# A change to a kernel

A Trainium2 kernel in raw Bass. Each change is traced through the code before it is run; then its result is given, and at the end why.

## The inputs

From the reference program:

~~~python
D_MODEL = 1024
BATCH = 1
SEQ = 512
DEPTH = 2
DEC_BATCH = 8
DEC_SEQ = 1
PAST_LEN = 2048
PAGE_SIZE = 128
N_A_LAYERS = DEPTH // 2
N_B_LAYERS = DEPTH - N_A_LAYERS
RMS_EPS = 1e-6
RW_HEAD = 64
RW_HEADS = D_MODEL // RW_HEAD
RW_DECAY_LORA = 64
RW_AAA_LORA = 64
RW_GATE_LORA = 128
RW_GN_EPS = 64e-5
N_HEADS = 16
HEAD_DIM = D_MODEL // N_HEADS
KV_HEADS = 4
GQA_R = N_HEADS // KV_HEADS
ATT_SCALE = HEAD_DIM ** -0.5
ROPE_DIMS = HEAD_DIM // 4
ROPE_THETA = 500000.0
N_KV_STREAMS = 6
CMP_BLOCK = 32
CMP_STRIDE = 16
CMP_HIDDEN = 2 * HEAD_DIM
SEL_BLOCK = 64
N_SEL = 16
N_LOCAL_BLOCKS = 2
FORCE_SCORE = 1.0e4
WINDOW = 512
WIN_Q_BLOCK = 128
SEL_Q_BLOCK = 16
N_GROUPS = 4
EXPERTS_PER_GROUP = 8
TOP_K_IN_GROUP = 2
D_EXPERT = 256
kernel_name = 'rwkv7_yoco_nsa_hmoe_step'
F32 = jnp.float32
~~~

The reference program's inputs, by name, type and shape:

~~~text
x_prompt: float32 [1, 512, 1024]
x_sample: float32 [8, 1, 1024]
state_wkv: float32 [1, 8, 16, 64, 64]
state_shift: float32 [1, 8, 1024]
cache_kv: float32 [160, 128, 4, 4, 64]
cache_win: float32 [8, 512, 2, 4, 64]
page_table: int32 [8, 16]
ln_mix: float32 [2, 1024]
ln_ffn: float32 [2, 1024]
ln_kv: float32 [1024]
ln_out: float32 [1024]
rw_mu: float32 [1, 6, 1024]
rw_wr: float32 [1, 1024, 1024]
rw_wk: float32 [1, 1024, 1024]
rw_wv: float32 [1, 1024, 1024]
rw_wo: float32 [1, 1024, 1024]
rw_w0: float32 [1, 1024]
rw_w1: float32 [1, 1024, 64]
rw_w2: float32 [1, 64, 1024]
rw_a0: float32 [1, 1024]
rw_a1: float32 [1, 1024, 64]
rw_a2: float32 [1, 64, 1024]
rw_g1: float32 [1, 1024, 128]
rw_g2: float32 [1, 128, 1024]
rw_kk: float32 [1, 1024]
rw_ka: float32 [1, 1024]
rw_rk: float32 [1, 16, 64]
rw_lnw: float32 [1, 1024]
rw_lnb: float32 [1, 1024]
w_kv: float32 [1024, 1536]
cmp_pe: float32 [2, 32, 64]
cmp_w1: float32 [2, 2048, 128]
cmp_b1: float32 [2, 128]
cmp_w2: float32 [2, 128, 64]
nsa_wqg: float32 [1, 1024, 1072]
nsa_wo: float32 [1, 1024, 1024]
moe_wrg: float32 [2, 1024, 4]
moe_brg: float32 [2, 4]
moe_wre: float32 [2, 1024, 32]
moe_bre: float32 [2, 32]
moe_wgate: float32 [2, 4, 8, 1024, 256]
moe_wup: float32 [2, 4, 8, 1024, 256]
moe_wdown: float32 [2, 4, 8, 256, 1024]
~~~

## The kernel

This version passes the check below. Parts that the changes do not touch are left out, as marked.

~~~python
from contextlib import ExitStack
import numpy as np
import concourse.bass as bass
from concourse import mybir
F32 = mybir.dt.float32
I32 = mybir.dt.int32
U32 = mybir.dt.uint32
BF16 = mybir.dt.bfloat16
ALU = mybir.AluOpType
ACT = mybir.ActivationFunctionType
AX = mybir.AxisListType
ds = bass.ds
P = 128
D = 1024
KT = D // P
TP = 512
NB = 8
NT = TP + NB
HALF = NT // 2
TT = TP // P
HD = 64
NH = 16
# ... lines 23 to 46 left out
GN_EPS = 64e-5
# ... lines 48 to 95 left out
    st = np.arange(NCMP_S)[:, None] * SUB
# ... lines 97 to 103 left out
    put("earlier", np.tile(e, (P, 1)))
# ... lines 105 to 123 left out
CCOL, CONSTS = build_constants()
NCONST = CONSTS.shape[1]
class Core:
    def __init__(self, nc, io):
        self.nc, self.io = nc, io
# ... lines 129 to 136 left out
        self.work = nc.alloc_sbuf_tensor("work", [P, 8320], F32)
        self.base = nc.alloc_sbuf_tensor("base_constants", [P, 384], F32)
        self.par = nc.alloc_sbuf_tensor("parameters", [P, 8 * len(PVEC)], F32)
        self.small = nc.alloc_sbuf_tensor("small", [P, 704], F32)
        self.z_state = nc.alloc_sbuf_tensor("z_state", [P, KT * HD], F32)
        psum = nc.alloc_psum_tensor("banks", [P, 8, 512], F32)
        self.psum = psum
        self.bank = [psum[:, b, :] for b in range(8)]
        self.pair = [psum[:, 2 * b:2 * b + 2, 0:NT // 2] for b in range(4)]
        self.ident, self.ones, self.headones = (self.base[:, 128 * n:128 * n + 128] for n in range(3))
        keep = nc.alloc_sbuf_tensor("keep", [P, 840], F32)
        self.gate = keep[:, 0:240].rearrange("p (n g) -> p n g", n=TT + 1)
# ... lines 149 to 167 left out
    def slot(self, n):
        return self.slots[:, n * KT * NT:(n + 1) * KT * NT].rearrange("p (k t) -> p k t", t=NT)
    def flat(self, n, count=1):
        return self.slots[:, n * KT * NT:(n + count) * KT * NT]
    def vec(self, name, k):
        c = 8 * PVEC.index(name) + k
        return self.par[:, c:c + 1]
# ... lines 175 to 179 left out
        self.nc, self.core, self.name = core.nc, core, name
    def __enter__(self):
        self.ctx, self.sems, self.last, self.starts = ExitStack(), [], self.core.last_sems, []
        return self
    def sem(self, name, start=0):
        self.sems.append(self.nc.alloc_semaphore(f"{name}_{self.name}"))
        if start:
            self.starts.append((self.sems[-1], start))
        return self.sems[-1]
    def block(self):
        self.nc.clear_and_free_semaphores(self.last)
        for sem, start in self.starts:
# ... lines 192 to 197 left out
        self.core.last_sems = self.sems
def warm_up(c, bank, count):
    for _ in range(count):
        c.nc.tensor.matmul(bank[:, 0:P], c.ones, c.ones, start=True, stop=True)
def load_parameters(c):
    nc, io = c.nc, c.io
    nv = len(PVEC) * 8
    rows = c.work[:, 0:256]
    src = [io["rw_mu"][0, n, :] for n in range(6)] + [
# ... lines 207 to 212 left out
        block = st.block()
        @block.sync
        def _(sp):
            sp.dma_start(c.base[:, :], io["consts"][:, 0:384]).then_inc(loaded, 16)
            sp.dma_start(c.pages, io["page_table"].rearrange("(a b) p -> a (b p)", a=1)).then_inc(tabled, 16)
            sp.wait_ge(cleared, 1)
            for n, v in enumerate(src):
                r, half = (8 * n) % P, (8 * n) // P
                sp.dma_start(rows[r:r + 8, half * P:half * P + P],
                             v.rearrange("(k p) -> k p", p=P)).then_inc(loaded, 16)
            sp.wait_ge(tabled, 16)
        @block.vector
        def _(dve):
            nc.vector.memset(rows, 0.0).then_inc(cleared, 1)
            dve.wait_ge(turned, 1)
            nc.vector.tensor_copy(c.par[:, 0:nv], c.bank[0][:, 0:nv])
        @block.tensor
        def _(pe):
            pe.wait_ge(loaded, 16 * (len(src) + 1))
            nc.tensor.transpose(c.bank[0][:, 0:P], rows[:, 0:P], c.ident)
            nc.tensor.transpose(c.bank[0][:, P:2 * P], rows[:, P:2 * P], c.ident).then_inc(turned, 1)
def load_tokens(c):
    nc, io = c.nc, c.io
# ... lines 236 to 238 left out
    with c.stage("tokens") as st:
        loaded, turned, moved = st.sem("rows_loaded"), st.sem("tile_in_psum"), st.sem("tile_moved")
        block = st.block()
        rows = [c.work[:, D * n:D * n + D] for n in range(len(tiles))]
        @block.sync
        def _(sp):
            for n, (src, _, _, m) in enumerate(tiles):
                sp.dma_start(rows[n][0:m, :], src).then_inc(loaded, 16)
# ... lines 247 to 257 left out
        def _(dve):
            for n, (_, dst, t0, m) in enumerate(tiles):
                dve.wait_ge(turned, n + 1)
                for a in range(2):
                    src = c.bank[2 * (n % 2) + a][:, :].rearrange("p (k t) -> p k t", t=P)
                    nc.vector.tensor_copy(dst[:, 4 * a:4 * a + 4, t0:t0 + m], src[:, :, 0:m]).then_inc(moved, 1)
def rms_norm(c, src, gain, dst, square):
    nc = c.nc
    rstd, root = c.work[:, 0:NT], c.work[:, NT:2 * NT]
    halves = lambda a: a.rearrange("p (s t) -> p s t", s=2)
    with c.stage("norm_" + gain) as st:
        squared = [st.sem(f"squares_ready{v}") for v in range(2)]
        summed, means, roots = st.sem("sums_in_psum"), st.sem("means_ready"), st.sem("roots_ready")
        block = st.block()
        @block.scalar
        def _(act):
            for k in range(0, KT, 2):
                nc.scalar.activation(square[:, k, :], src[:, k, :], ACT.Square).then_inc(squared[0], 1)
            act.wait_ge(means, 1)
            nc.scalar.activation(root, root, ACT.Sqrt).then_inc(roots, 1)
        @block.tensor
        def _(pe):
            for k in range(KT):
                pe.wait_ge(squared[k % 2], k // 2 + 1)
                for s in range(2):
                    last = nc.tensor.matmul(c.pair[0][:, s, :], c.ones, square[:, k, HALF * s:HALF * s + HALF],
                                            start=(k == 0), stop=(k == KT - 1))
            last.then_inc(summed, 1)
        @block.vector
        def _(dve):
# ... lines 288 to 290 left out
            nc.vector.tensor_scalar(halves(root), c.pair[0], 1.0 / D, EPS, ALU.mult, ALU.add).then_inc(means, 1)
            dve.wait_ge(roots, 1)
# ... lines 293 to 296 left out
def project(c, name, x, kt, weight, tiles, evacuate, engine, out_rows=P, beside=None, aside=None):
# ... lines 298 to 302 left out
    with c.stage(name) as st:
        ready = [st.sem(f"weight_ready{u}") for u in range(U)]
        done, free = st.sem("tiles_done"), st.sem("bank_free")
        block = st.block()
        @block.sync
        def _(sp):
            with sp.Fori(0, tiles // U) as i:
                for u in range(U):
                    sp.wait_ge(done, i * U + (u + 1))
                    sp.dma_start(ring[u], wv[:, :, ds((i * U + u) * out_rows, out_rows)]).then_inc(ready[u], 16)
        @block.tensor
        def _(pe):
            pe.sem_inc(done, U)
            warm_up(c, c.bank[7], 7)
            with pe.Fori(0, tiles // U) as i:
                for u in range(U):
                    pe.wait_ge(ready[u], i * 16 + 16)
                    pe.wait_ge(free, i * U + (u + 1))
# ... lines 321 to 328 left out
        def copies(eng):
            eng.sem_inc(free, U)
            with eng.Fori(0, tiles // U) as i:
                for u in range(U):
                    eng.wait_ge(done, i * U + (U + u + 1))
                    evacuate(eng, i * U + u, c.pair[u][0:out_rows]).then_inc(free, 1)
# ... lines 335 to 340 left out
def copy_to(c, dst, rows=P):
# ... lines 342 to 352 left out
        block = st.block()
        @block.vector
        def _(dve):
            body(dve)
# ... lines 357 to 360 left out
        block = st.block()
        @block.tensor
        def _(pe):
            for n, (a, b, _) in enumerate(stores):
                if n >= 2:
                    pe.wait_ge(moved, 2 * (n - 1))
                for k in range(KT):
                    last = nc.tensor.transpose(c.bank[2 * (n % 2) + k // 4][0:b - a, P * (k % 4):P * (k % 4) + P],
                                               src[:, k, a:b], c.ident)
                last.then_inc(turned, 1)
        @block.vector
        def _(dve):
            for n, (a, b, _) in enumerate(stores):
                dve.wait_ge(turned, n + 1)
                for k in range(2):
                    nc.vector.tensor_copy(c.work[0:b - a, D * n + 512 * k:D * n + 512 * k + 512],
                                          c.bank[2 * (n % 2) + k][0:b - a, :]).then_inc(moved, 1)
        @block.sync
        def _(sp):
            for n, (a, b, dst) in enumerate(stores):
                sp.wait_ge(moved, 2 * (n + 1))
                sp.dma_start(dst, c.work[0:b - a, D * n:D * n + D]).then_inc(stored, 16)
            sp.wait_ge(stored, 16 * len(stores))
def rwkv_inputs(c):
    nc, io = c.nc, c.io
# ... lines 386 to 389 left out
    halves = lambda x: x.rearrange("p (s t) -> p s t", s=2)
    span = lambda s: slice(HALF * s, HALF * s + HALF)
# ... lines 392 to 402 left out
    with c.stage("low_rank") as st:
# ... lines 404 to 408 left out
        block = st.block()
# ... lines 410 to 420 left out
        def _(pe):
            mm = nc.tensor.matmul
# ... lines 423 to 459 left out
        def _(act):
            go = nc.scalar.activation
            act.wait_ge(wa_first, 1)
            go(halves(hidden_wa[0:HD]), c.pair[0][0:HD], ACT.Tanh).then_inc(wa_hidden, 1)
            go(halves(hidden_wa[HD:P]), c.pair[0][HD:P], ACT.Copy).then_inc(wa_hidden, 1)
            for m in range(KT):
                x = 2 * ((m + 1) % 2)
                act.wait_ge(second_in, m + 1)
                go(halves(w[:, m, :]), c.pair[x], ACT.Sigmoid, bias=c.vec("w0", m)).then_inc(second_out, 1)
                go(halves(a[:, m, :]), c.pair[x + 1], ACT.Sigmoid, bias=c.vec("a0", m)).then_inc(second_out, 1)
            act.wait_ge(g_first, 1)
            go(halves(hidden_g), c.pair[2], ACT.Sigmoid).then_inc(g_hidden, 1)
            for m in range(KT):
                act.wait_ge(second_in, KT + m + 1)
                go(halves(g[:, m, :]), c.pair[m % 4], ACT.Copy).then_inc(second_out, 1)
# ... lines 475 to 497 left out
    bonus = c.work[:, 0:KT * NT].rearrange("p (k t) -> p k t", t=NT)
    square = [c.work[:, NT * n:NT * n + NT] for n in range(2)]
# ... lines 500 to 502 left out
    inverse = c.spare[0:NH, 0:NT]
    to_head = c.small[:, 576:606]
    of_head = [c.small[0:NH, 64:576], c.z_state[0:NH, :]]
# ... lines 506 to 509 left out
    with c.stage("rwkv_projections") as st:
        st.sems += tile_in
        constants_in = st.sem("constants_loaded")
        done, moved = st.sem("tiles_done"), st.sem("tiles_moved")
        squared, summed = st.sem("squares_ready"), st.sem("square_sums_in_psum")
        clamped, rooted, inverted = st.sem("sums_clamped"), st.sem("norms_ready"), st.sem("inverse_norms_ready")
        spread, keyed = st.sem("inverse_norms_in_psum"), st.sem("keys_scaled")
# ... lines 517 to 519 left out
        block = st.block()
        @block.sync
        def _(sp):
            table = lambda name, rows=P: io["consts"][0:rows, CCOL[name][0]:CCOL[name][1]]
            sp.dma_start(keep, table("keep")).then_inc(constants_in, 16)
            sp.dma_start(to_head, table("headsel")).then_inc(constants_in, 16)
            for n in range(2):
                sp.dma_start(of_head[n], table("headback", NH)[:, 512 * n:512 * n + 512]).then_inc(constants_in, 16)
# ... lines 528 to 531 left out
        def _(pool):
            c.copy_pages(pool, range(NB * NPG))
        @block.tensor
        def _(pe):
            mm = nc.tensor.matmul
# ... lines 537 to 546 left out
            def sum_squares(k):
                pe.wait_ge(squared, k + 1)
                for s in range(2):
                    last = mm(c.pair[2][0:NH, s, :], to_head[:, 14 - 2 * k:30 - 2 * k], square[k % 2][:, span(s)],
                              start=(k == 0), stop=(k == KT - 1))
                last.then_inc(summed, 1)
            def spread_inverse(k):
                pe.wait_ge(inverted, 1)
                if k >= 2:
                    pe.wait_ge(keyed, k - 1)
                for s in range(2):
                    last = mm(c.pair[3 - k % 2][:, s, :], of_head[k // 4][:, P * (k % 4):P * (k % 4) + P],
                              inverse[:, span(s)], start=True, stop=True)
                last.then_inc(spread, 1)
# ... lines 561 to 569 left out
            pe.wait_ge(constants_in, 64)
# ... lines 571 to 580 left out
        def _(act):
            out = [k_, r, v]
            def move(t):
                act.wait_ge(done, t + 1)
                nc.scalar.activation(halves(out[t // KT][:, t % KT, :]), c.pair[t % 2], ACT.Copy).then_inc(moved, 1)
            def growth(k):
                if k == 0:
                    act.wait_ge(squared, KT)
# ... lines 589 to 597 left out
            for m in range(KT):
                move(KT + m)
                if m == 0:
                    act.wait_ge(clamped, 1)
                    nc.scalar.activation(inverse, inverse, ACT.Sqrt).then_inc(rooted, 1)
# ... lines 603 to 606 left out
        def _(dve):
            tt, ts, stt = nc.vector.tensor_tensor, nc.vector.tensor_scalar, nc.vector.scalar_tensor_tensor
            dve.wait_ge(constants_in, 64)
            for k in range(KT):
                ts(w[:, k, :], w[:, k, :], NLOG, None, ALU.mult)
                ts(factor[k % 2], a[:, k, :], -1.0, c.vec("ka", k), ALU.add, ALU.mult)
# ... lines 613 to 618 left out
                ts(kk[:, k, :], k_[:, k, :], c.vec("kk", k), None, ALU.mult)
                stt(k_[:, k, :], factor[k % 2], 1.0, k_[:, k, :], ALU.add, ALU.mult)
                if k >= 2:
                    dve.wait_ge(summed, k - 1)
                dve.drain()
                tt(square[k % 2], kk[:, k, :], kk[:, k, :], ALU.mult).then_inc(squared, 1)
            dve.wait_ge(summed, KT)
            ts(halves(inverse), c.pair[2][0:NH], 1e-24, None, ALU.max).then_inc(clamped, 1)
            dve.wait_ge(rooted, 1)
            nc.vector.reciprocal(inverse, inverse).then_inc(inverted, 1)
            for k in range(KT):
                dve.wait_ge(moved, KT + k + 1)
                stt(bonus[:, k, :], r[:, k, :], c.vec("rk", k), k_[:, k, :], ALU.mult, ALU.mult).then_inc(weighed, 1)
                dve.wait_ge(spread, k + 1)
                tt(halves(kk[:, k, :]), halves(kk[:, k, :]), c.pair[3 - k % 2], ALU.mult).then_inc(keyed, 1)
# ... lines 634 to 642 left out
            for k in range(KT):
                dve.wait_ge(moved, 2 * KT + k + 1)
                dve.wait_ge(bonus_in, k + 1)
                tt(halves(bonus[:, k, :]), c.pair[2 + k % 2], halves(v[:, k, :]), ALU.mult).then_inc(bonus_out, 1)
                dve.drain()
                stt(bonus[:, k, :], bonus[:, k, :], c.vec("lnb", k), g[:, k, :], ALU.add, ALU.mult)
def sample_state(c):
    nc, io = c.nc, c.io
    arrays = [c.slot(6), c.slot(5), c.slot(3), c.slot(7), c.slot(1), c.slot(8)]
    scratch = nc.dram_tensor("sample_vectors", [6, NB, D], F32).ap()
    out_scratch = nc.dram_tensor("sample_mixed", [NB, D], F32).ap()
    rows = [c.flat(4)[0:NB, 0:4 * D].rearrange("b (n e) -> b n e", e=D),
            c.work[0:NB, 4160:4160 + 2 * D].rearrange("b (n e) -> b n e", e=D)]
    S = c.flat(2)[:, 0:HD * HD].rearrange("p (i j) -> p i j", j=HD)
    with c.stage("sample_vectors") as st:
        turned, moved, stored = st.sem("rows_in_psum"), st.sem("rows_moved"), st.sem("rows_stored")
        block = st.block()
        @block.tensor
        def _(pe):
            for n, a in enumerate(arrays):
                if n >= 2:
                    pe.wait_ge(moved, 2 * (n - 1))
                for k in range(KT):
                    last = nc.tensor.transpose(c.bank[2 * (n % 2) + k // 4][0:NB, P * (k % 4):P * (k % 4) + P],
                                               a[:, k, TP:NT], c.ident)
                last.then_inc(turned, 1)
        @block.vector
        def _(dve):
            for n in range(6):
                dve.wait_ge(turned, n + 1)
                for k in range(2):
                    nc.vector.tensor_copy(rows[n // 4][:, n % 4, 512 * k:512 * k + 512],
                                          c.bank[2 * (n % 2) + k][0:NB, :]).then_inc(moved, 1)
        @block.sync
        def _(sp):
            sp.dma_start(S, io["state_wkv"][0].rearrange("b h i j -> (b h) i j")).then_inc(stored, 16)
            sp.wait_ge(moved, 12)
            sp.dma_start(scratch[0:4].rearrange("n b e -> b n e"), rows[0]).then_inc(stored, 16)
            sp.dma_start(scratch[4:6].rearrange("n b e -> b n e"), rows[1]).then_inc(stored, 16)
            sp.wait_ge(stored, 48)
    t1 = c.flat(1)[:, 0:HD * HD].rearrange("p (i j) -> p i j", j=HD)
    t2 = c.flat(4)[:, 0:HD * HD].rearrange("p (i j) -> p i j", j=HD)
    vec = c.work[:, 6272:6272 + 6 * HD].rearrange("p (n d) -> p n d", d=HD)
    sa, o = c.work[:, 6784:6784 + HD], c.work[:, 6848:6848 + HD]
    key = lambda n: vec[:, n, :].unsqueeze(1).to_broadcast([P, HD, HD])
    val = lambda a: a.unsqueeze(2).to_broadcast([P, HD, HD])
    with c.stage("sample_state") as st:
# ... lines 690 to 692 left out
        block = st.block()
        @block.sync
        def _(sp):
            sp.dma_start(vec, scratch.rearrange("n b (h d) -> (b h) n d", d=HD)).then_inc(loaded, 16)
            sp.wait_ge(stepped, 1)
            sp.dma_start(io["o_sample_wkv"][0].rearrange("b h i j -> (b h) i j"), S).then_inc(stored, 16)
            sp.wait_ge(mixed, 1)
            sp.dma_start(out_scratch.rearrange("b (h d) -> (b h) d", d=HD), o).then_inc(stored, 16)
            sp.wait_ge(stored, 32)
        @block.gpsimd
        def _(pool):
            pool.wait_ge(loaded, 16)
            nc.gpsimd.tensor_tensor(t2, key(1), val(vec[:, 2, :]), ALU.mult).then_inc(outer_ready, 1)
# ... lines 706 to 724 left out
    with c.stage("sample_output") as st:
        loaded, turned = st.sem("rows_loaded"), st.sem("columns_in_psum")
        block = st.block()
        @block.sync
        def _(sp):
            sp.dma_start(back, out_scratch).then_inc(loaded, 16)
        @block.tensor
        def _(pe):
            pe.wait_ge(loaded, 16)
            for k in range(KT):
                last = nc.tensor.transpose(c.bank[0][:, NB * k:NB * k + NB], back[:, P * k:P * k + P],
                                           c.ident[0:NB, 0:NB])
            last.then_inc(turned, 1)
        @block.vector
        def _(dve):
            dve.wait_ge(turned, 1)
            nc.vector.tensor_copy(c.slot(6)[:, :, TP:NT], c.bank[0][:, 0:NB * KT].rearrange("p (k b) -> p k b", b=NB))
def rwkv_chunks(c):
    nc, io = c.nc, c.io
    lo, hi = CCOL["ident64"][0], CCOL["joinT0"][1]
    table = c.small[:, 64:64 + hi - lo]
    const = lambda name: table[:, CCOL[name][0] - lo:CCOL[name][1] - lo]
# ... lines 747 to 754 left out
    source = {"r": c.slot(6), "k": c.slot(5), "v": c.slot(3), "a": c.slot(7), "b": c.slot(8)}
# ... lines 756 to 779 left out
        for x, (i, _, name) in enumerate([o for o in order if o[1] == u]):
# ... lines 781 to 783 left out
    with c.stage("rwkv_chunks") as st:
# ... lines 785 to 789 left out
        block = st.block()
# ... lines 791 to 793 left out
        def in_sbuf(eng, i, u, names, before=None):
# ... lines 795 to 807 left out
        def _(sp):
            sp.dma_start(table, io["consts"][:, lo:hi]).then_inc(table_in, 16)
            sp.dma_start(io["o_sample_win"][:, 0:WIN - 1].rearrange("b t s g d -> b (t s g d)"),
                         io["cache_win"][:, 1:WIN].rearrange("b t s g d -> b (t s g d)")).then_inc(window_moved, 16)
            sp.wait_ge(window_moved, 16)
        @block.tensor
        def _(pe):
            def product(i, u, name, terms, needs=()):
                in_sbuf(pe, i, u, needs, before=name)
                out = bank(i, u, name)
                for k in range(KT):
                    for q in range(2):
                        half = slice(HD * q, HD * q + HD)
                        for x, (left, right) in enumerate(terms):
                            moving = const("ident64") if right == "ident" else block_of(i, u, right)[:, k, :]
# ... lines 823 to 826 left out
            for i, u, name in order:
# ... lines 828 to 846 left out
                if name in ("Bt", "Kt", "Vt"):
                    product(i, u, name, [(name[0].lower(), "ident")])
# ... lines 849 to 861 left out
        def _(act):
            for i, u, name in order:
                stem = name.rstrip("12345")
                if stem in ("X", "Bt", "Kt", "Vt", "RHS", "U"):
                    take(act, i, u, name, lambda p: nc.scalar.copy(block_of(i, u, stem), p))
                if stem == "O":
                    take(act, i, u, name, lambda p: nc.scalar.copy(block_of(i, u, "r"), p))
# ... lines 869 to 905 left out
                if name == "Z":
                    take(dve, i, u, name, lambda p: tt(Z, Z, p, ALU.add))
                    dve.drain()
                    n = 2 * i + u
                    tt(Z, Z, ends[:, :, n:n + 1].to_broadcast([P, KT, HD]), ALU.mult).then_inc(state_ready, 1)
def rwkv_state_out(c):
    nc, io = c.nc, c.io
    Z = c.z_state[:, :].rearrange("p (k i) -> p k i", i=HD)
    rows = c.work[0:HD, KT * NT:KT * NT + D]
    with c.stage("rwkv_state_out") as st:
        turned, moved, stored = st.sem("state_in_psum"), st.sem("state_moved"), st.sem("state_stored")
        block = st.block()
        @block.tensor
        def _(pe):
            for k in range(KT):
                last = nc.tensor.transpose(c.bank[k // 4][0:HD, P * (k % 4):P * (k % 4) + P], Z[:, k, :], c.ident)
            last.then_inc(turned, 1)
        @block.vector
        def _(dve):
            dve.wait_ge(turned, 1)
            for a in range(2):
                nc.vector.tensor_copy(rows[:, 512 * a:512 * a + 512], c.bank[a][0:HD, :]).then_inc(moved, 1)
        @block.sync
        def _(sp):
            sp.wait_ge(moved, 2)
            sp.dma_start(io["o_prompt_wkv"][0, 0].rearrange("h i j -> i h j"),
# ... lines 932 to 1002 stand in the diff
        self.nc = nc
        room = [c.flat(4, 6)[:, 6144 * u:6144 * (u + 1)] for u in range(4)]
        room += [c.flat(1, 3)[:, 6144 * u:6144 * (u + 1)] for u in range(2)]
        self.gate = [b[:, 0:2048] for b in room]
        self.up = [b[:, 2048:4096] for b in room]
        self.down = [b[:, 4096:6144] for b in room]
        self.gate_up_of = [b[:, 0:4096].rearrange("p (a k f) -> p k a f", a=2, f=FE) for b in room]
        self.down_of = [b[:, 4096:6144].rearrange("p (k n) -> p k n", n=D) for b in room]
        self.gate_rows = io["moe_wgate"].rearrange("l g e (p k) f -> (l g e p) (k f)", p=P)
        self.up_rows = io["moe_wup"].rearrange("l g e (p k) f -> (l g e p) (k f)", p=P)
        self.down_rows = io["moe_wdown"].rearrange("l g e (p k) d -> (l g e p) (k d)", p=P)
        self.gate_up_loaded = [nc.alloc_semaphore(f"gate_up_loaded{s}_weights{layer}") for s in range(3)]
        self.down_loaded = [nc.alloc_semaphore(f"down_loaded{s}_weights{layer}") for s in range(3)]
        self.over_rows = c.over_rows
        self.first = E * layer
    def load_gate_up(self, eng, q):
        s, pair = q % 3, 2 * (q // 3) + q % 3
        for j in range(2):
            e, u = self.first + 2 * pair + j, 2 * s + j
            eng.dma_start(self.gate[u], self.gate_rows[P * e:P * e + P]).then_inc(self.gate_up_loaded[s], 16)
            eng.dma_start(self.up[u], self.up_rows[P * e:P * e + P]).then_inc(self.gate_up_loaded[s], 16)
    def load_down(self, eng, q):
        s, pair = q % 3, 2 * (q // 3) + q % 3
        for j in range(2):
            e, u = self.first + 2 * pair + j, 2 * s + j
            eng.dma_start(self.down[u], self.down_rows[P * e:P * e + P]).then_inc(self.down_loaded[s], 16)
    def pick(self, dst, rows, o, sem):
        self.nc.gpsimd.indirect_dma_start(
            out=dst, out_offset=None, in_=rows,
            in_offset=bass.IndirectOffsetOnAxis(ap=self.over_rows[:, o:o + 1], axis=0),
            bounds_check=2 * E * P - 1, oob_is_err=False).then_inc(sem, 16)
    def pick_gate_up(self, q):
        for j in range(2):
            o = 2 * (q // 3) + j
            self.pick(self.gate[4 + j], self.gate_rows, o, self.gate_up_loaded[2])
# ... lines 1038 to 1041 left out
def route(c, layer, weights):
    nc, io = c.nc, c.io
    x = c.slot(1)
    NTILE, NL, NG, EG = TT + 1, 36, 4, 8
    MORE = NT // SEAT
# ... lines 1047 to 1049 left out
    def area(*shape):
        n = int(np.prod(shape))
        a = c.work[:, at[0]:at[0] + n]
        at[0] += n
        return a if len(shape) == 1 else a.rearrange("p (a b) -> p a b", b=shape[1])
# ... lines 1055 to 1061 left out
    both, place, spill = area(NTILE, E), area(NTILE, E), area(NTILE, E)
    valid, token, before = area(NTILE, 1), area(NTILE, 1), area(P)
# ... lines 1064 to 1073 left out
    rows = c.flat(2, 2)[:, 0:NTILE * D].rearrange("p (n e) -> p n e", e=D)
    lists = c.lists.rearrange("(j p) w -> p j w", p=P)
    wide = lambda a, n: a.to_broadcast([P, NTILE, n])
    with c.stage(f"route{layer}") as st:
# ... lines 1078 to 1083 left out
        block = st.block()
        @block.sync
        def _(sp):
# ... lines 1087 to 1090 left out
            for dst, name in ((rank4, "rank4"), (rank8, "rank8"), (valid, "valid"), (token, "token"),
                              (before, "triangle"), (seats, "seats"), (over_id, "overid")):
                sp.dma_start(dst, io["consts"][:, CCOL[name][0]:CCOL[name][1]]).then_inc(loaded, 16)
# ... lines 1094 to 1111 left out
        def _(pe):
# ... lines 1113 to 1120 left out
            for n in range(NTILE):
# ... lines 1122 to 1124 left out
                for k in range(KT):
                    last = nc.tensor.transpose(c.bank[(1, 5)[n % 2] + k // 4][0:m, P * (k % 4):P * (k % 4) + P],
                                               x[:, k, P * n:P * n + m], c.ident)
# ... lines 1128 to 1139 left out
        def _(act):
            def move(*tiles):
                for n in tiles:
                    m = P if n < TT else NB
                    act.wait_ge(turned, n + 1)
                    into = rows[0:m, n].rearrange("s (l k x) -> s l k x", l=8, x=16)
# ... lines 1146 to 1158 left out
            act.dma_start(c.token_rows[0:TP].rearrange("(n p) e -> p n e", p=P), rows[:, 0:TT]).then_inc(stored, 16)
            act.dma_start(c.token_rows[TP:NT], rows[0:NB, TT]).then_inc(stored, 16)
            act.wait_ge(stored, 32)
        @block.vector
        def _(dve):
# ... lines 1164 to 1225 left out
            nc.vector.reciprocal(w1, w1)
# ... lines 1227 to 1279 left out
def experts(c, layer, weights):
    nc, io = c.nc, c.io
# ... lines 1282 to 1292 left out
    with c.stage(f"experts{layer}") as st:
# ... lines 1294 to 1297 left out
        turned, tokens, multiplied, hidden = (st.sem(n) for n in (
# ... lines 1299 to 1301 left out
        block = st.block()
        @block.sync
        def _(sp):
            for q in range(3, PAIRS):
                if q % 3 < 2:
                    sp.wait_ge(multiplied, q - 2)
                    weights.load_gate_up(sp, q)
                    sp.wait_ge(finished, q - 2)
                    weights.load_down(sp, q)
        @block.gpsimd
        def _(pool):
            def fetch(q):
                if q >= 2:
                    pool.wait_ge(turned, q - 1)
                nc.gpsimd.indirect_dma_start(
                    out=xg[q % 2], out_offset=None, in_=c.token_rows,
                    in_offset=bass.IndirectOffsetOnAxis(ap=c.job_lists[:, order[q], 0:1], axis=0),
                    bounds_check=NT - 1, oob_is_err=False).then_inc(gathered[q % 2], 16)
            def send(q):
                pool.wait_ge(weighted, q + 1)
                nc.gpsimd.indirect_dma_start(
                    out=c.expert_rows, out_offset=bass.IndirectOffsetOnAxis(ap=c.job_lists[:, order[q], 1:2], axis=0),
                    in_=y[q % 2], in_offset=None,
                    bounds_check=2 * NT - 1, oob_is_err=False).then_inc(scattered[q % 2], 16)
# ... lines 1326 to 1331 left out
            for q in range(PAIRS):
                if q + 3 < PAIRS:
                    fetch(q + 3)
                if q % 3 == 2 and q + 3 < PAIRS:
                    pool.wait_ge(multiplied, q + 1)
# ... lines 1337 to 1343 left out
        def _(pe):
            mm, tr = nc.tensor.matmul, nc.tensor.transpose
            def turn_tokens(q):
# ... lines 1347 to 1349 left out
                for k in range(KT):
                    last = tr(c.bank[2 + k // 4][:, P * (k % 4):P * (k % 4) + P], xg[q % 2][:, P * k:P * k + P],
                              c.ident)
                last.then_inc(turned, 1)
            def gate_up(q):
# ... lines 1355 to 1363 left out
                last.then_inc(multiplied, 1)
# ... lines 1365 to 1391 left out
        def _(act):
            def take_tokens(q):
                act.wait_ge(turned, q + 1)
                if q >= 2:
                    act.wait_ge(multiplied, q - 1)
# ... lines 1397 to 1400 left out
            def gate(q):
                act.wait_ge(multiplied, q + 1)
                if q >= 2:
                    act.wait_ge(hidden, q - 1)
                nc.scalar.activation(silu[q % 2], c.bank[q % 2][:, 0:FE], ACT.Silu).then_inc(silu_ready, 1)
# ... lines 1406 to 1414 left out
        def _(dve):
            def multiply(q):
# ... lines 1417 to 1444 left out
def combine(c, layer):
    nc = c.nc
    h, NTILE = c.slot(0), TT + 1
    rows = c.flat(2, 3)[:, 0:NTILE * 2 * D].rearrange("p (n a e) -> p n a e", a=2, e=D)
    with c.stage(f"combine{layer}") as st:
        loaded = [st.sem(f"rows_loaded{n}") for n in range(NTILE)]
        summed, turned, added = st.sem("rows_summed"), st.sem("sums_turned"), st.sem("sums_added")
        block = st.block()
        @block.sync
        def _(sp):
            for n in range(NTILE):
                m = P if n < TT else NB
                two = c.expert_rows[2 * P * n:2 * P * n + 2 * m].rearrange("(p a) e -> p a e", a=2)
                sp.dma_start(rows[0:m, n], two).then_inc(loaded[n], 16)
        @block.tensor
        def _(pe):
            for n in range(NTILE):
                m = P if n < TT else NB
                pe.wait_ge(summed, n + 1)
# ... lines 1464 to 1470 left out
        def _(pool):
            for n in range(NTILE):
                m = P if n < TT else NB
                pool.wait_ge(loaded[n], 16)
                nc.gpsimd.tensor_tensor(rows[0:m, n, 0, :], rows[0:m, n, 0, :], rows[0:m, n, 1, :],
                                        ALU.add).then_inc(summed, 1)
        @block.vector
        def _(dve):
            for n in range(NTILE):
                m = P if n < TT else NB
                dve.wait_ge(turned, n + 1)
                for a in range(2):
                    o = h[:, 4 * a:4 * a + 4, P * n:P * n + m]
                    src = c.bank[2 * (n % 2) + a].rearrange("p (k t) -> p k t", t=P)[:, :, 0:m]
                    nc.vector.tensor_tensor(o, o, src, ALU.add).then_inc(added, 1)
# ... lines 1486 to 1492 left out
KVW = NSTR * KVH * HD
KVT = KVW // P
def rotate(c, name, src, dst, tiles):
    nc, io = c.nc, c.io
# ... lines 1497 to 1499 left out
    halves = lambda a: a.rearrange("p (s t) -> p s t", s=2)
    with c.stage(name) as st:
        loaded, full, taken = st.sem("tables_loaded"), st.sem("partners_in_psum"), st.sem("partners_taken")
        block = st.block()
        @block.sync
        def _(sp):
            for dst_, n in ((cos, "cos"), (sin, "sin"), (swap, "swap")):
                sp.dma_start(dst_, io["consts"][:, CCOL[n][0]:CCOL[n][1]]).then_inc(loaded, 16)
# ... lines 1508 to 1518 left out
        def _(dve):
            dve.wait_ge(loaded, 48)
            for x, m in enumerate(tiles):
                dve.wait_ge(full, x + 1)
                part = parts[x % 2]
                nc.vector.tensor_tensor(halves(part), c.pair[x % 4], halves(sin), ALU.mult).then_inc(taken, 1)
# ... lines 1525 to 1527 left out
def kv_rows(c):
    nc, io = c.nc, c.io
    kv = c.flat(2, 2)[:, 0:KVT * NT].rearrange("p (k t) -> p k t", t=NT)
    rows = c.flat(4, 2)[:, 0:(TT + 1) * KVW].rearrange("p (n e) -> p n e", e=KVW)
    with c.stage("kv_rows") as st:
        turned, moved, stored = st.sem("rows_in_psum"), st.sem("rows_moved"), st.sem("rows_stored")
        block = st.block()
# ... lines 1535 to 1546 left out
        def _(dve):
            nc.vector.tensor_copy(c.kv_sample, kv[:, :, TP:NT])
            for x, (n, a) in enumerate(jobs):
                m = P if n < TT else NB
                dve.wait_ge(turned, x + 1)
                nc.vector.tensor_copy(rows[0:m, n, 512 * a:512 * a + 512], c.bank[x % 8][0:m, :]).then_inc(moved, 1)
        @block.sync
        def _(sp):
            stores = 0
            for n in range(TT):
                sp.wait_ge(moved, 3 * (n + 1))
                sp.dma_start(io["o_prompt_rows"][0, P * n:P * n + P].rearrange("t s g d -> t (s g d)"),
                             rows[:, n, 0:4 * RW]).then_inc(stored, 16)
                sp.dma_start(io["o_prompt_win"][0, P * n:P * n + P].rearrange("t s g d -> t (s g d)"),
                             rows[:, n, 4 * RW:KVW]).then_inc(stored, 16)
                stores += 2
            sp.wait_ge(moved, len(jobs))
            sp.dma_start(io["o_sample_rows"][:, 0].rearrange("b s g d -> b (s g d)"),
                         rows[0:NB, TT, 0:4 * RW]).then_inc(stored, 16)
            sp.dma_start(io["o_sample_win"][:, WIN - 1].rearrange("b s g d -> b (s g d)"),
                         rows[0:NB, TT, 4 * RW:KVW]).then_inc(stored, 16)
# ... lines 1568 to 1574 left out
    io = c.io
# ... lines 1576 to 1587 left out
    nc, io = c.nc, c.io
# ... lines 1589 to 1603 left out
        block = st.block()
        @block.sync
        def _(sp):
            load_compression(c, sp, w1, w2, pe_rows, b1, loaded)
# ... lines 1608 to 1651 left out
        def _(act):
            act.wait_ge(hid_in, 1)
            act.wait_ge(bias_out, 1)
            for v in range(2):
                nc.scalar.activation(G[v], c.bank[6 + v][:, 0:KVH * NCMP_P].rearrange("p (g n) -> p g n", g=KVH),
                                     ACT.Gelu_apprx_tanh, bias=c.cmp_bias[:, v:v + 1]).then_inc(hid_out, 1)
def gates(c):
    nc, io = c.nc, c.io
# ... lines 1660 to 1664 left out
        block = st.block()
        @block.gpsimd
        def _(pool):
            nc.gpsimd.memset(c.gate, 0.0).then_inc(cleared, 1)
# ... lines 1669 to 1684 left out
        def _(sp):
            sp.dma_start(w, io["nsa_wqg"][0][:, D:D + NGATE].rearrange("(k p) n -> p k n", p=P)).then_inc(loaded, 16)
            sp.wait_ge(ready, 1)
            sp.dma_start(c.gate_rows, c.gate[0:NB, TT, :]).then_inc(stored, 16)
            sp.wait_ge(stored, 16)
        @block.tensor
        def _(pe):
            pe.wait_ge(loaded, 16)
            for n in range(TT + 1):
                m = P if n < TT else NB
                for k in range(KT):
                    last = nc.tensor.matmul(c.bank[0][0:m, NGATE * n:NGATE * n + NGATE], x[:, k, P * n:P * n + m],
                                            w[:, k, :], start=(k == 0), stop=(k == KT - 1))
            last.then_inc(full, 1)
        @block.scalar
        def _(act):
            act.wait_ge(cleared, 1)
            act.wait_ge(full, 1)
            nc.scalar.activation(c.gate[:, 0:TT, :], c.bank[0][:, 0:TT * NGATE].rearrange("p (a b) -> p a b", b=NGATE),
                                 ACT.Sigmoid)
            nc.scalar.activation(c.gate[0:NB, TT, :], c.bank[0][0:NB, TT * NGATE:(TT + 1) * NGATE], ACT.Sigmoid)
            act.drain().then_inc(ready, 1)
def prompt_attention(c):
    nc, io = c.nc, c.io
    q_plain, q_rot = c.slot(6), c.slot(7)
    rows = c.flat(4, 2)[:, 0:(TT + 1) * KVW].rearrange("p (n e) -> p n e", e=KVW)
    mixed_t = c.slot(9)
    work, at = c.work, [0]
    def area(n):
        at[0] += n
        assert at[0] <= 8320
        return work[:, at[0] - n:at[0]]
# ... lines 1717 to 1740 left out
    with c.stage("prompt_attention") as st:
        loaded, masks_ready, keys_scaled = st.sem("tables_loaded"), st.sem("masks_ready"), st.sem("keys_scaled")
        scored, topped, expd, scaled = (st.sem(n) for n in (
            "scores_in_psum", "maximum_ready", "probabilities_ready", "probabilities_scaled"))
        lowered, inverted, weighted = st.sem("differences_ready"), st.sem("totals_inverted"), st.sem("heads_scaled")
        p_in, first_out, second_out = st.sem("turned_in_psum"), st.sem("first_turned"), st.sem("second_turned")
        multiplied, added = st.sem("values_multiplied"), st.sem("output_moved")
        block = st.block()
        S = [[c.bank[0], c.bank[1]], [c.bank[2], c.bank[3]]]
# ... lines 1750 to 1752 left out
        def _(sp):
            sp.dma_start(far, io["consts"][:, CCOL["cmpfar"][0]:CCOL["cmpfar"][1]]).then_inc(loaded, 16)
            sp.dma_start(one_row, io["consts"][:, CCOL["cmpone"][0]:CCOL["cmpone"][1]]).then_inc(loaded, 16)
            sp.dma_start(causal, io["consts"][:, CCOL["causal"][0]:CCOL["causal"][1]]).then_inc(loaded, 16)
            c.sample.load_first(sp)
        @block.gpsimd
        def _(pool):
# ... lines 1760 to 1762 left out
            for x in plain:
# ... lines 1764 to 1766 left out
                for h in range(2):
                    gate = 12 * g + 3 * (2 * rp + h) + 1 + b
# ... lines 1769 to 1773 left out
        def _(pe):
            mm, tr = nc.tensor.matmul, nc.tensor.transpose
# ... lines 1776 to 1943 left out
class SampleMemory:
    def __init__(self, c):
        nc = c.nc
        f, w, at = c.flat(1, 8), c.work, [0]
        def area(n, rows=P):
            at[0] += n
            assert at[0] <= 8320
            return w[0:rows, at[0] - n:at[0]]
# ... lines 1952 to 1963 left out
        self.earlier, self.rank, self.tie = (late[:, NSB * NSB * x:NSB * NSB * (x + 1)] for x in range(3))
# ... lines 1965 to 1976 left out
        self.gate, self.own_seq, self.new8 = area(3), area(NB), area(NB)
# ... lines 1978 to 1983 left out
        self.constants_in = nc.alloc_semaphore("sample_constants_loaded")
# ... lines 1985 to 2005 left out
def sample_attention(c):
    nc, io = c.nc, c.io
# ... lines 2008 to 2012 left out
    with c.stage("sample_attention") as st:
# ... lines 2014 to 2034 left out
        block = st.block()
        PAGES, KEYS, SCORE, HIDDEN, SMALL, O = c.bank[0:2], c.bank[2], c.bank[3], c.bank[4], c.bank[5], c.bank[6:8]
        @block.sync
        def _(sp):
            def load_keys(u):
# ... lines 2040 to 2042 left out
                for n in range(4):
                    b = 2 * n + par
                    src = c.pages_of(2)[b, :, 4 * x:4 * x + 4] if x < 4 else window[b, :, :, 0]
# ... lines 2046 to 2085 left out
        def _(pe):
            mm, tr = nc.tensor.matmul, nc.tensor.transpose
# ... lines 2088 to 2460 left out
    arrays, io = _lay_out(inputs), {}
    for name, a in arrays.items():
        io[name] = nc.dram_tensor(f"in_{name}", a.shape, mybir.dt.from_np(a.dtype), kind="ExternalInput").ap()
    for name, shape in _OUTS:
        io[name] = nc.dram_tensor(name, shape, F32, kind="ExternalOutput").ap()
# ... lines 2466 to 2468 left out
~~~

## The check

Each version is built for the chip and then run in the instruction-level simulator with its race detector on. The run must end, and the outputs must be finite and agree with the reference within bounds. A version can fail by a data race, a semaphore race, a deadlock, NaN or inf, wrong values, a read of memory that it has not written, or a refusal by the build. The simulator fills memory that was never written with NaN and refuses most reads of bytes that still belong to an earlier tile.

## Change 1, to the kernel above

~~~diff
--- before.py
+++ after.py
@@ -932,71 +932,110 @@
                          rows.rearrange("i (h j) -> i h j", j=HD)).then_inc(stored, 16)
             sp.wait_ge(stored, 16)
 def rwkv_finish(c):
-    nc = c.nc
-    o, g, centred, normed = c.slot(6), c.slot(9), c.slot(1), c.slot(2)
+    nc, io = c.nc, c.io
+    o, g, scaled = c.slot(6), c.slot(9), c.slot(1)
     bonus = c.work[:, 0:KT * NT].rearrange("p (k t) -> p k t", t=NT)
-    rn = [c.work[:, KT * NT + NT * n:KT * NT + NT * n + NT] for n in range(2)]
-    halves = lambda a: a.rearrange("p (s t) -> p s t", s=2)
+    free = [KT * NT]
+    def area(n):
+        free[0] += n
+        return c.work[:, free[0] - n:free[0]]
+    square = [area(HALF) for _ in range(4)]
+    centre, to_head = area(P), area(30)
+    inverse = [area(HALF)[0:NH] for _ in range(2)]
+    of_head = area(KT * P)[0:NH]
+    span = lambda s: slice(HALF * s, HALF * s + HALF)
+    steps = [(s, k) for s in range(2) for k in range(KT)]
     with c.stage("rwkv_finish") as st:
-        mean, centred_ready, squared, var, var_read, roots, scaled = (st.sem(n) for n in (
-            "mean_in_psum", "centred_ready", "squares_ready", "variance_in_psum", "variance_ready",
-            "deviation_ready", "tile_scaled"))
-        inverted = st.sem("deviation_inverted")
+        constants_in, centring = st.sem("constants_loaded"), st.sem("centring_matrix_ready")
+        centred, squared, gated = st.sem("centred_in_psum"), st.sem("squares_ready"), st.sem("gated_ready")
+        summed, variance, rooted, inverted = (st.sem(n) for n in (
+            "square_sums_in_psum", "variance_ready", "deviation_ready", "inverse_deviation_ready"))
+        spread, multiplied = st.sem("inverse_deviation_in_psum"), st.sem("tiles_multiplied")
         block = st.block()
-        def sums(src, k, pair):
-            for s in range(2):
-                last = nc.tensor.matmul(pair[:, s, :], c.headones, src[:, k, HALF * s:HALF * s + HALF],
-                                        start=True, stop=True)
-            return last
+        CENTRED, SUMS, SPREAD = c.bank[0:4], c.bank[4:6], c.bank[6:8]
+        @block.sync
+        def _(sp):
+            table = lambda name, rows=P: io["consts"][0:rows, CCOL[name][0]:CCOL[name][1]]
+            sp.dma_start(to_head, table("headsel")).then_inc(constants_in, 16)
+            sp.dma_start(of_head, table("headback", NH)).then_inc(constants_in, 16)
         @block.tensor
         def _(pe):
-            for k in range(KT + 1):
-                if k < KT:
-                    if k >= 2:
-                        pe.wait_ge(centred_ready, k - 1)
-                    sums(o, k, c.pair[k % 2]).then_inc(mean, 1)
-                if k >= 1:
-                    pe.wait_ge(squared, k)
-                    if k >= 3:
-                        pe.wait_ge(var_read, k - 2)
-                    sums(normed, k - 1, c.pair[2 + (k - 1) % 2]).then_inc(var, 1)
+            mm = nc.tensor.matmul
+            def centre_tile(x):
+                s, k = steps[x]
+                if x >= 4:
+                    pe.wait_ge(squared, x - 3)
+                    pe.wait_ge(gated, x - 3)
+                mm(CENTRED[x % 4][:, 0:HALF], centre, o[:, k, span(s)], start=True, stop=True).then_inc(centred, 1)
+            def sum_squares(x):
+                s, k = steps[x]
+                pe.wait_ge(squared, x + 1)
+                last = mm(SUMS[s][0:NH, 0:HALF], to_head[:, 14 - 2 * k:30 - 2 * k], square[x % 4], start=(k == 0),
+                          stop=(k == KT - 1))
+                last.then_inc(summed, 1)
+            def spread_inverse(x):
+                s, k = steps[x]
+                pe.wait_ge(inverted, s + 1)
+                if x >= 2:
+                    pe.wait_ge(multiplied, x - 1)
+                mm(SPREAD[x % 2][:, 0:HALF], of_head[:, P * k:P * k + P], inverse[s], start=True, stop=True).then_inc(
+                    spread, 1)
+            pe.wait_ge(centring, 1)
+            for x in range(len(steps) + 2):
+                if x < len(steps):
+                    centre_tile(x)
+                if x == 0:
+                    pe.wait_ge(constants_in, 32)
+                if 2 <= x:
+                    sum_squares(x - 2)
+                if x >= KT + 2:
+                    spread_inverse(x - KT - 2)
+            for x in range(KT, 2 * KT):
+                spread_inverse(x)
         @block.scalar
         def _(act):
-            for k in range(KT + 1):
-                if k < KT:
-                    act.wait_ge(centred_ready, k + 1)
-                    nc.scalar.activation(normed[:, k, :], centred[:, k, :], ACT.Square).then_inc(squared, 1)
-                if k >= 1:
-                    act.wait_ge(var_read, k)
-                    nc.scalar.activation(rn[(k - 1) % 2], rn[(k - 1) % 2], ACT.Sqrt).then_inc(roots, 1)
-        @block.gpsimd
-        def _(pool):
-            for k in range(KT):
-                pool.wait_ge(inverted, k + 1)
-                nc.gpsimd.tensor_tensor(normed[:, k, :], centred[:, k, :], rn[k % 2], ALU.mult).then_inc(scaled, 1)
+            def root(s):
+                act.wait_ge(variance, s + 1)
+                nc.scalar.activation(inverse[s], inverse[s], ACT.Sqrt).then_inc(rooted, 1)
+            for x in range(len(steps)):
+                act.wait_ge(centred, x + 1)
+                if x >= 4:
+                    act.wait_ge(summed, x - 3)
+                nc.scalar.activation(square[x % 4], CENTRED[x % 4][:, 0:HALF], ACT.Square).then_inc(squared, 1)
+                if x == KT + 1:
+                    root(0)
+            root(1)
         @block.vector
         def _(dve):
-            for k in range(KT + 2):
-                if k < KT:
-                    dve.wait_ge(mean, k + 1)
-                    nc.vector.scalar_tensor_tensor(halves(centred[:, k, :]), c.pair[k % 2], -1.0 / HD, halves(o[:, k, :]),
-                                                   ALU.mult, ALU.add).then_inc(centred_ready, 1)
-                if 1 <= k < KT + 1:
-                    dve.wait_ge(var, k)
-                    if k >= 3:
-                        dve.wait_ge(scaled, k - 2)
-                    nc.vector.tensor_scalar(halves(rn[(k - 1) % 2]), c.pair[2 + (k - 1) % 2], 1.0 / HD, GN_EPS,
-                                            ALU.mult, ALU.add).then_inc(var_read, 1)
-                if 1 <= k < KT + 1:
-                    dve.wait_ge(roots, k)
-                    nc.vector.reciprocal(rn[(k - 1) % 2], rn[(k - 1) % 2]).then_inc(inverted, 1)
-                if k >= 2:
-                    j = k - 2
-                    dve.wait_ge(scaled, j + 1)
-                    nc.vector.scalar_tensor_tensor(o[:, j, :], normed[:, j, :], c.vec("lnw", j), g[:, j, :],
-                                                   ALU.mult, ALU.mult)
-                    dve.drain()
-                    nc.vector.tensor_tensor(o[:, j, :], o[:, j, :], bonus[:, j, :], ALU.add)
+            def gate(x):
+                s, k = steps[x]
+                dve.wait_ge(centred, x + 1)
+                nc.vector.scalar_tensor_tensor(scaled[:, k, span(s)], CENTRED[x % 4][:, 0:HALF], c.vec("lnw", k),
+                                               g[:, k, span(s)], ALU.mult, ALU.mult).then_inc(gated, 1)
+            def invert(s):
+                dve.wait_ge(summed, KT * (s + 1))
+                nc.vector.tensor_scalar(inverse[s], SUMS[s][0:NH, 0:HALF], 1.0 / HD, GN_EPS, ALU.mult,
+                                        ALU.add).then_inc(variance, 1)
+                dve.wait_ge(rooted, s + 1)
+                nc.vector.reciprocal(inverse[s], inverse[s]).then_inc(inverted, 1)
+            def multiply(x):
+                s, k = steps[x]
+                dve.wait_ge(spread, x + 1)
+                nc.vector.tensor_tensor(scaled[:, k, span(s)], scaled[:, k, span(s)], SPREAD[x % 2][:, 0:HALF],
+                                        ALU.mult).then_inc(multiplied, 1)
+                dve.drain()
+                nc.vector.tensor_tensor(o[:, k, span(s)], scaled[:, k, span(s)], bonus[:, k, span(s)], ALU.add)
+            nc.vector.scalar_tensor_tensor(centre, c.headones, -1.0 / HD, c.ident, ALU.mult, ALU.add)
+            dve.drain().then_inc(centring, 1)
+            for x in range(KT + 2):
+                gate(x)
+            invert(0)
+            for x in range(KT + 2, 2 * KT):
+                multiply(x - KT - 2)
+                gate(x)
+            invert(1)
+            for x in range(KT - 2, 2 * KT):
+                multiply(x)
 class ExpertWeights:
     def __init__(self, c, layer):
         nc, io = c.nc, c.io
~~~

### Trace

1. The diff, in order.
 - Names: `centred, normed, rn` go. `scaled = c.slot(1)` arrives, and slot 2 is no longer used here.
 - `area` carves `c.work` from column 4160 for `square`, `centre`, `to_head`, `inverse` and `of_head`.
 - The old semaphores give way to eleven new ones. Banks become CENTRED 0-3, SUMS 4-5 and SPREAD 6-7.
 - A sync queue with two loads is new, and the gpsimd queue is removed.
 - The PE, ACT and DVE bodies are rewritten over 16 steps (s, k).

2. Space and sources. Four squares take 4160-5200, centre 5200-5328, to_head 5328-5358, the inverses 5358-5878 and of_head 5878-6902. The tensor has 8320 columns. `bonus` ends at 4160, so nothing overlaps it. The preceding state store used work 4160-5184 and ends with `sp.wait_ge(stored, 16)`. Are the new operands written before use? `centre` is written by DVE, then `dve.drain().then_inc(centring, 1)`, and PE waits on it. The two tables give 32, which PE awaits before any `sum_squares` or `spread_inverse`. Both are covered.

3. Shapes and operands. HALF is 260, so each fp32 output occupies 1040 bytes of a 2048-byte bank. For k=0 the selector is columns 14:30, and for k=7 it is 0:16, inside 30. The sum is [16,260]. The spread contracts 16 rows of `of_head[:, P*k:P*k+P]` with `inverse[s]`, giving [128,260]. `gate` takes one PSUM tensor, a pointer scalar and an SBUF tensor, and `multiply` takes one PSUM tensor. These are legal.

4. Values. `centre` is ident - headones/64, which is symmetric, so the matmul gives o minus its head mean. Squares are summed per head, scaled by 1/64, raised by GN_EPS, rooted and inverted. The result is centred·lnw·g·inverse + bonus, the old formula in another order. In `SUMS[s]` only k=0 starts a group, and each half owns its bank, so no flag clears another group.

5. Does the PE schedule stall? At x=4, `centre_tile(4)` needs squared 1 and gated 1, both from step 0. At x=9, `sum_squares(7)` brings summed to 8, which releases `invert(0)` after gates 0-9. ACT has squared step 9 and then runs `root(0)`. At x=10, PE issues centre 10, sum 8 (squared 9 is already given) and then waits for inverted 1. DVE supplies it once rooted reaches 1. There is no cycle.

6. Middle and last trips. At x=12, `spread_inverse(2)` needs multiplied 1, from DVE's first loop multiply. At x=15, centre needs gated 12 and spread 5 needs multiplied 4; DVE reaches both through multiply(3) and gate(12). At x=17, sum 15 gives summed 16 before spread 7 asks for multiplied 6, which is multiply(5). `invert(1)` can finish, and spread 8 needs inverted 2 and multiplied 7, where multiply(6) uses spread 7. Multiplies 0-5 and 6-15 total 16. The counters agree.

7. Reuse of buffers. `square[x % 4]` is rewritten after summed x-3, meaning step x-4 was read. A SPREAD bank is rewritten after multiply(x-2). A CENTRED bank is rewritten only after both squared and gated reach x-3, so PE cannot overwrite either reader. The write to `o` follows spread x+1, issued behind centre x on PE; the Trainium skill's TensorE page states that matmuls complete in program order. Different halves do not meet.

8. Same-engine reads on DVE. Could multiply(0) read an unfinished gate(0)? PE awaited gated 7 at centre 10 before the spread that DVE awaits, so completion is carried round. For step 15, multiply(6) includes `dve.drain()` after gate(15). Within each multiply, a drain parts the product from the add. In `inverse[s]` the three passes are joined by variance, rooted and inverted. This family closes.

9. What orders the two readers of CENTRED against each other? ACT has `act.wait_ge(centred, x + 1)` and reads `CENTRED[x % 4][:, 0:HALF]`. DVE has `dve.wait_ge(centred, x + 1)` and reads the same expression. For x=0, both are released by centred 1 and both read bank 0, all 128 partitions, columns 0-259. ACT has no wait on gated and DVE none on squared. The PE waits of step 7 protect the next write, four steps later, and do not order these two reads.

10. Can some other wait part them? For x=5, ACT also waits for summed 2, which depends on squares 0-1 and not on gate 5. For x=10, DVE first waits for spread 1 through multiply(0), while ACT waits for summed 7; neither implies that the other finished step 10. The overlap is therefore open at every step and nearly sure at x=0, where both queues are idle. DVE has just drained `centre`, and ACT has nothing earlier.

11. Is a shared read harmless? As a byte race it is, since neither writes. As a bank access it is not: the Trainium skill's PSUM page says two different engines on one bank and 32-partition quadrant collide, with a ScalarE read against a VectorE read expressly included, and that the readers mostly return wrong data. The removed code had no such pair: DVE alone read PSUM, and ACT worked on SBUF. The rest of the rewritten body keeps engines on separate banks: DVE reads SUMS[0] while PE fills SUMS[1], and SPREAD alternates.

12. Forecast. Deadlock, space, uninitialised reads and arithmetic find no support. The standing fault is the unordered ACT and DVE read of one CENTRED bank, met at the first step. Whether the simulator's detector counts two reads as a bank conflict is not shown by the printed lines, so a pass remains quite possible; the chip rule and the code together point to a PSUM bank conflict.

Verdict before the run: it fails with a data race (chance of passing: 42 in 100).

### Result

The version failed with a data race.

~~~text
PsumBankConflict: PSUM bank conflict (core 0): Activation READ(banks) and the earlier DVE READ(banks) both use PSUM bank 0, partitions 0-31, and nothing orders them: the earlier instruction is DVE instruction #406 and engine Activation is only synchronized with DVE instructions through #405.
Prior Instruction I-8869 : DVE TensorScalarPtr wait:S[centred_in_psum_12_rwkv_finish]>=1 out=[dt.float32@slots_set+4160:[[41600, 128], [1, 260]]] in=[dt.float32@banks_set:[[4096, 128], [1, 260]], dt.float32@parameters_set+136:[[152, 128], [1, 1]], dt.float32@slots_set+37440:[[41600, 128], [1, 260]]] op0=AluOpType.mult reverse0=False op1=AluOpType.mult reverse1=False apply_transpose=False is_tensor_scalar_addr=False is_scalar_tensor_tensor=True is_tensor_tensor_scan=False negate_second_output=False  update:S[gated_ready_12_rwkv_finish]++1
Current Instruction I-8817 : ACT Activation wait:S[centred_in_psum_12_rwkv_finish]>=1 out=[dt.float32@work_set+4160:[[8320, 128], [1, 260]]] in=[dt.float32@banks_set:[[4096, 128], [1, 260]], 0, 1, 0] func=ActivationFunctionType.Square  update:S[squares_ready_12_rwkv_finish]++1
~~~

## Trying a fix

Steps 9 to 11 found it: I-8869 is gate(0) on DVE and I-8817 is Square 0 on ACT, both released by centred_in_psum 1, both on bank 0. One repair is to order each pair; an ACT wait on `gated`, which every gate already raises, needs no new semaphore.

~~~diff
--- before.py
+++ after.py
@@ -1002,4 +1002,5 @@
                 if x >= 4:
                     act.wait_ge(summed, x - 3)
+                act.wait_ge(gated, x + 1)
                 nc.scalar.activation(square[x % 4], CENTRED[x % 4][:, 0:HALF], ACT.Square).then_inc(squared, 1)
                 if x == KT + 1:
~~~

Square x now follows gate x, and the PE rewrite still follows both. The new risk is a cycle. Gates 0-9 need only earlier squares, so summed 8 is reached before invert(0), and ACT reaches root(0) after gate 9. Later, gate 10 needs spread 1, which needs squared 9; gate 15 needs spread 6, issued before sum 15 asks for squared 16. No cycle appears. SUMS and SPREAD already alternate under waits, so a hidden second conflict seems unlikely. Chance of passing: 92 in 100.

The patched version passed the check.

The pass confirms that the added wait satisfies the detector without a stall; the patched version was not run on a chip. The patch cures the fault: each Square follows its `gate`. It gives up overlap of ACT's Square with DVE's gate of the same step, and Square 10 now also follows multiply(0). "Gates 0-9 need only earlier squares" is false: centre 9, for one, also needs `gated` 6 and follows `constants_in` 32.

## Why change 1 failed

The Trainium skill's PSUM page gives the rule: two engines on one bank and quadrant need an order, reads included. Before the change, DVE was the only reader of PSUM here, and ACT squared the SBUF tile `centred`. When the unpatched reads overlap, a chip would be harmed: the page reports `PSUM_COLLISION` and mostly wrong data for a ScalarE read against a VectorE read. This kernel on a chip was not run.

The trace in hindsight. The forecast of the failure was right. Step 9 decided it by finding one increment that releases both readers, and step 11 supplied the rule.

Step 6 is false where it says, of `gated` 12 and multiplied 4, "DVE reaches both through multiply(3) and gate(12)". `gate(0)` gives 1, so `gated` 12 is reached by `gate(11)`; `gate(12)` gives 13. Multiplied 4 is indeed `multiply(3)`, and the no-stall conclusion stands.

Step 12 left open whether the detector counts two reads as a conflict. The failing run settles that it does. The pass of the patched version also agrees with step 4 about values and with steps 5 to 8 about stalls and reuse, in the simulator.

To carry over. When a change lets two engines access one PSUM bank in the same 32-partition quadrant, two reads and disjoint columns included, check that a wait, direct or through other engines, orders the two accesses against each other; waits that guard only the next TensorE write do not order two readers.
